# A change to a kernel

A Trainium2 kernel in raw Bass. Each change is traced through the code before it is run; then its result is given, and at the end why.

## The inputs

From the reference program:

~~~python
D_MODEL = 1024
BATCH = 1
SEQ = 256
DEPTH = 2
RET_HEADS = 4
RET_DK = 256
RET_DV = 512
RET_CHUNK = 128
ROPE_BASE = 10000.0
GN_EPS = 1e-5
NSA_HEADS = 16
NSA_KV_GROUPS = 2
NSA_HD = 64
CMP_LEN = 32
CMP_STRIDE = 16
CMP_HIDDEN = 256
SEL_BLOCK = 64
SEL_TOPK = 8
WINDOW = 512
NSA_Q_BLOCK = 64
FORCED_SCORE = 1e4
REL_BUCKETS = 32
REL_MAX_DIST = 128
FFN_HIDDEN = -(-8 * D_MODEL // (3 * 256)) * 256
EPS = 1e-6
NEG_INF = -1e30
SPLIT_SIZES = (RET_HEADS * RET_DK, RET_HEADS * RET_DK, RET_HEADS * RET_DV, RET_HEADS * RET_DV,
               NSA_HEADS * NSA_HD, 6 * NSA_KV_GROUPS * NSA_HD, 3 * NSA_HEADS, D_MODEL, D_MODEL)
C_IN = sum(SPLIT_SIZES)
CHUNK = 64
Q_BLOCK = 128
HEAD_DIM = 64
A_HEADS = 4
B_HEADS = 8
C_HEADS = 8
IDX_HEADS = 4
IDX_DIM = 64
TOPK_MAX = 256
N_BRANCHES = 3
D_FF = 4 * D_MODEL
PLE_DIM = 256
ROPE_THETA = 10000.0
A_QK = A_HEADS * 2 * HEAD_DIM
A_V = A_HEADS * 2 * HEAD_DIM
A_WIDTH = A_V
B_WIDTH = B_HEADS * HEAD_DIM
C_WIDTH = C_HEADS * HEAD_DIM
def setup_inputs(seed=0):
    out = dict(first_inputs(seed))
    for name, value in second_inputs(seed + 1).items():
        if name != "x":
            out[name + "_2"] = value
    return out
def setup_inputs(seed=0):
    import zlib
    import numpy as np
    out = dict(_drawn_inputs(seed))
    spreads = {}
    factors = {'norm_mix_g': 3.096,
     'cmp_pos_k': 8.0,
     'cmp_pos_v': 4.785,
     'norm_ffn_g': 3.227,
     'norm_final_g': 3.292,
     'a_q_norm_2': 2.772,
     'a_k_norm_2': 3.012,
     'a_lambda_2': 2.74,
     'c_q_norm_2': 8.0,
     'c_k_norm_2': 8.0,
     'idx_k_norm_2': 3.05,
     'ple_norm_2': 6.29}
    for name, (base, spread) in spreads.items():
        noise = np.random.default_rng([zlib.crc32(name.encode()), seed]).standard_normal(out[name].shape)
        drawn = base * np.exp(spread * noise) if base else spread * noise
        out[name] = __import__('jax').numpy.asarray(drawn.astype(out[name].dtype))
    for name, factor in factors.items():
        out[name] = (out[name] * factor).astype(out[name].dtype)
    return out
~~~

## The kernel

This version passes the check below. Parts that the changes do not touch are left out, as marked.

~~~python
from contextlib import ExitStack
import math
import numpy as np
# ... lines 4 to 9 stand in the diff
AX = mybir.AxisListType.X
P = 128
T = 256
D = 1024
KD = D // P
LAYERS = 2
# ... lines 16 to 21 stand in the diff
NC = (T - 32) // 16 + 1
FF = 2816
KF = FF // P
ACCS = 3
class Plan:
    def __init__(self, banks, ring):
        self.banks, self.ring, self.names, self.tiles, self.count, self.before = banks, ring, [], {}, 0, {}
    def add(self, name, tiles=0):
        self.before[name] = len(self.names)
        self.names.append(name)
        self.tiles[name] = list(range(self.count, self.count + tiles))
        self.count += tiles
    def n(self, name):
        return self.before[name]
    def bank(self, name):
        return self.before[name] % self.banks
    def units_of_bank(self, b):
# ... lines 39 to 44 stand in the diff
    for h in range(RH):
        p.add(f"qr{h}", 1)
# ... lines 47 to 76 left out
    for u in range(4):
        p.add(f"wo{u}", 1)
    p.add("norm2")
    for u in range(FF // W):
        p.add(f"fa{u}", 1)
# ... lines 82 to 88 stand in the diff
    0, 128, 256, 384, 512, 1024, 1536, 3072, 3073, 3074, 3075
C1 = 3083
def first_block(nc, outer, ring, x, x_in, w1, m1, c1, onehot, onehot_rev, flip_in, rel):
    plan = first_plan()
    UNITS = len(plan.names)
    with ExitStack() as ctx:
        def sb(name, shape):
# ... lines 96 to 122 stand in the diff
        work = sb("work", [P, 2 * 800 + 2 * 1024])
# ... lines 124 to 129 stand in the diff
        th = thb[:, 0:4, :].rearrange("p (b c) t -> p b (c t)", b=2)
        rstd = sb("rstd", [P, 2, T])
# ... lines 132 to 141 left out
        lga = ctx.enter_context(nc.psum_tensor("lga", [P, 512], F32))
        lgb = ctx.enter_context(nc.psum_tensor("lgb", [P, 512], F32))
# ... lines 144 to 154 left out
        loaded = [sem(f"tile_loaded{s}") for s in range(RING)]
        misc_in, con_in, x_in_s = sem("misc_loaded"), sem("con_loaded"), sem("x_loaded")
        row_out, bias_in, flipped, bias_set = sem("row_stored"), sem("bias_loaded"), sem("flipped"), sem("bias_set")
        tab_set, row_made, row_copied, cb_made, cb_copied = (sem(n) for n in (
            "tab_set", "row_made", "row_copied", "cb_made", "cb_copied"))
        unit_done = sem("unit_done")
        bank_read = [sem(f"bank_read{b}") for b in range(ACCS)]
        squares, h_ready, x_final = sem("squares"), sem("h_ready"), sem("x_final")
        rstd_ready, final_root = sem("rstd_ready"), sem("final_root")
        rot_added, wins_ready, gates_set = sem("rot_added"), sem("wins_ready"), sem("gates_set")
# ... lines 165 to 176 stand in the diff
            b = plan.bank(name)
            eng.wait_ge(bank_read[b], L * plan.units_of_bank(b) + plan.n(name) // ACCS + 1)
        block = ctx.enter_context(nc.Block())
        @block.sync
        def _(sp):
            sp.dma_start(x[:], x_in).then_inc(x_in_s, 16)
            sp.dma_start(con[:], c1).then_inc(con_in, 16)
            sp.dma_start(tab[0:32, :], rel).then_inc(con_in, 16)
            sp.dma_start(oh, onehot).then_inc(con_in, 16)
            sp.dma_start(ohr, onehot_rev).then_inc(con_in, 16)
            sp.dma_start(flip, flip_in).then_inc(con_in, 16)
            for L in range(LAYERS):
                if L:
                    sp.wait_ge(h_ready, L * 16)
                sp.dma_start(misc[:], m1[L]).then_inc(misc_in, 16)
                for name in plan.names:
# ... lines 193 to 204 stand in the diff
                            sp.wait_ge(row_copied, 1)
                            sp.dma_start(row_dram[:, :], rowb).then_inc(row_out, 16)
                            sp.wait_ge(row_out, 16)
                            sp.dma_start(biasr.rearrange("p (h n) -> p h n", h=NH),
# ... lines 209 to 211 left out
        def _(pe):
            mm = nc.tensor.matmul
            def begin(L, name):
                b, n = plan.bank(name), plan.n(name)
                before = L * plan.units_of_bank(b) + n // ACCS
                if before:
                    pe.wait_ge(bank_read[b], before)
                return acc[b]
            def tile(L, t):
                s = t % RING
                pe.wait_ge(loaded[s], 16 * (L * plan.tiles_of_slot(s) + t // RING + 1))
                return ring[:, s]
            def features(L, name, src, chunks=KD):
                ps = begin(L, name)
                ws = [tile(L, t) for t in plan.tiles[name]]
                for j in range(2):
                    for k in range(chunks):
# ... lines 229 to 234 stand in the diff
                for j in range(2):
                    for k in range(KD):
                        last = mm(ps[:, j, :], src[:, k, j * P:(j + 1) * P], w[:, k, :],
                                  start=(k == 0), stop=(k == KD - 1))
                last.then_inc(unit_done, 1)
            def norm(L, name, base):
                ps = begin(L, name)
                for k in range(KD):
                    if k % 2 == 0:
                        pe.wait_ge(squares, base + k // 2 + 1)
                    last = mm(ps[:, 0, :], m_one, sq[:, k, :], start=(k == 0), stop=(k == KD - 1))
                last.then_inc(unit_done, 1)
# ... lines 247 to 254 left out
            for L in range(LAYERS):
# ... lines 256 to 394 left out
                features(L, "wn3", on)
                var(3)
# ... lines 397 to 413 stand in the diff
                last = mm(acc[0][:, 0, :], m_one, sq[:, k, :], start=(k == 0), stop=(k == KD - 1))
            last.then_inc(unit_done, 1)
        @block.scalar
        def _(act):
            op = nc.scalar.activation
            def squares_of():
                for p in range(4):
                    yield p
                    op(sq[:, 2 * p:2 * p + 2, :], x[:, 2 * p:2 * p + 2, :], ACT.Square).then_inc(squares, 1)
# ... lines 423 to 427 left out
            for qt in range(2):
                src = (lga, lgb)[qt][:, 0:NC * NH].rearrange("p (n h) -> p h n", n=NC)
# ... lines 430 to 433 left out
            for L in range(LAYERS):
# ... lines 435 to 507 left out
                take_heads(3)
                square_devs(2)
# ... lines 510 to 523 stand in the diff
            op(rstd[:, 0, :], acc[0][:, 0, :], ACT.Sqrt, bias=con[:, C_EPS:C_EPS + 1]).then_inc(final_root, 1)
        @block.vector
        def _(dve):
            v = nc.vector
            links = [0]
            def linked(ins):
# ... lines 530 to 536 stand in the diff
                    v.scalar_tensor_tensor(out=h[:, k, :], in0=x[:, k, :], scalar=misc[:, gain + k:gain + k + 1],
                                           in1=rstd[:, 0, :], op0=ALU.mult, op1=ALU.mult).then_inc(h_ready, 1)
# ... lines 539 to 545 stand in the diff
                    if n >= 2:
                        dve.wait_ge(rot_added, L * 8 + n - 1)
# ... lines 548 to 563 left out
                first = gates[:, 0, :].rearrange("p (h b) -> p h b", b=3)[:, :, 0]
# ... lines 565 to 623 left out
                def take_nsa(u):
                    done(dve, L, f"wn{u}")
                    v.scalar_tensor_tensor(out=mix[:, 2 * u:2 * u + 2, :], in0=thb[:, 2 * u:2 * u + 2, :], scalar=1.0,
                                           in1=unit(f"wn{u}")[:], op0=ALU.add, op1=ALU.mult) \
                        .then_inc(read(f"wn{u}"), 1)
                for u in range(RH):
# ... lines 630 to 635 stand in the diff
                        dve.wait_ge(mix_ready, L * 4 + u - 1)
                    v.scalar_tensor_tensor(out=part[:, u % 2, :].rearrange("p (a t) -> p a t", a=2),
# ... lines 638 to 656 stand in the diff
            dve.wait_ge(final_root, 1)
            linked(v.reciprocal(rstd[:, 0, :], rstd[:, 0, :]))
# ... lines 659 to 664 left out
        def _(pool):
            g_ = nc.gpsimd
# ... lines 667 to 672 left out
            for L in range(LAYERS):
# ... lines 674 to 697 left out
                for u in range(RH):
# ... lines 699 to 701 left out
                    g_.tensor_tensor(G[:, 4 * u:4 * u + 4, :], G[:, 4 * u:4 * u + 4, :], dev[:, u % 2], ALU.mult) \
                        .then_inc(y_ready, 1)
                for u in range(4):
                    taken(pool, L, f"wr{u}")
# ... lines 706 to 711 stand in the diff
def weight_tiles(w):
    k, n = w.shape
    out = []
    for u in range(n // W):
# ... lines 716 to 778 left out
HID = 4 * D
KH = HID // P
TOP = 64
ACCS2 = 4
GONE = -3e38
QK_ITEMS = ("ik", "iq", "ck0", "ck1", "cq0", "cq1", "ak0", "ak1", "aq0", "aq1")
def second_plan():
# ... lines 786 to 823 left out
    for u in range(4):
        p.add(f"dn{u}", 4)
    p.add("norm3")
    for u in range(4):
        p.add(f"pg{u}", 1)
# ... lines 829 to 835 stand in the diff
E_ID, E_ONE, E_G1, E_G64, E_HEAD, E_ROT, E_TRI, E_NEG, E_CH, E_S01, E_SNEG, E_FREQ, E_EPS, E_EPS64 = \
# ... lines 837 to 842 left out
def second_block(nc, outer, ring, x, w2, m2, c2, pos, pt, out):
    plan = second_plan()
    UNITS = len(plan.names)
    with ExitStack() as ctx:
        def sb(name, shape, dt=F32):
            return ctx.enter_context(nc.sbuf_tensor("b_" + name, shape, dt))
        def sem(name):
# ... lines 850 to 882 stand in the diff
        sinb = sb("sinb", [P, T])
        posi = sb("posi", [P, T], I32)
        ang = mrg[:, 0, :]
        turn = mrg[:, 1:3, :]
# ... lines 887 to 900 left out
        loaded = [sem(f"tile_loaded{s}") for s in range(RING)]
        misc_in, con_in, p_in, out_stored = sem("misc_loaded"), sem("con_loaded"), sem("p_loaded"), sem("out_stored")
        unit_done = sem("unit_done")
        bank_read = [sem(f"bank_read{b}") for b in range(ACCS2)]
        angles, rope_set = sem("angles"), sem("rope_set")
        squares, h_ready, x_ple = sem("squares"), sem("h_ready"), sem("x_ple")
        qk_rstd, qk_out = sem("qk_rstd"), sem("qk_out")
        idx_done, rel_ready, chosen_ready, lam_exp = sem("idx_done"), sem("rel_ready"), sem("chosen"), sem("lam_exp")
        lam_in, lam_set = sem("lam_in"), sem("lam_set")
        z_done, ln_ready, z_read, sp_ready, zs_done, e_ready, a_ready, bo_done, yb_ready = (sem(n) for n in (
            "z_done", "ln_ready", "z_read", "sp_ready", "zs_done", "e_ready", "a_ready", "bo_done", "yb_ready"))
        c_lg, c_read, c_max, c_exp, c_coef, c_prob, c_tr, c_pt, c_av, yc_ready = (sem("c_" + n) for n in (
            "logits", "read", "max", "exp", "coef", "prob", "transposed", "probT", "values", "y"))
        a_lg, a_read, a_max, a_exp, a_coef, a_prob, a_tr, a_pt, a_av, a_raw, a_rstd, ya_ready = (
# ... lines 915 to 932 stand in the diff
            sp.dma_start(con[:], c2).then_inc(con_in, 16)
            sp.dma_start(posi[:], pos).then_inc(con_in, 16)
            for L in range(LAYERS):
# ... lines 936 to 944 stand in the diff
                            sp.wait_ge(h_ready, L * 24)
                            sp.wait_ge(x_ple, L * 4)
                        sp.dma_start(misc[:], m2[L]).then_inc(misc_in, 16)
                        sp.dma_start(pin[:], pt[L]).then_inc(p_in, 16)
            sp.wait_ge(x_ple, LAYERS * 4)
            sp.dma_start(out, x[:]).then_inc(out_stored, 16)
            sp.wait_ge(out_stored, 16)
        @block.tensor
        def _(pe):
            mm = nc.tensor.matmul
            def begin(L, name):
                b, n = plan.bank(name), plan.n(name)
                before = L * plan.units_of_bank(b) + n // ACCS2
                if before:
                    pe.wait_ge(bank_read[b], before)
                return acc[b]
            def tile(L, t):
                s = t % RING
                pe.wait_ge(loaded[s], 16 * (L * plan.tiles_of_slot(s) + t // RING + 1))
                return ring[:, s]
            def features(L, name, src, chunks=KD):
                ps = begin(L, name)
                ws = [tile(L, t) for t in plan.tiles[name]]
                for j in range(2):
                    for k in range(chunks):
# ... lines 970 to 975 stand in the diff
                for j in range(2):
                    for k in range(chunks):
                        last = mm(ps[:, j, :], w[:, k, at + j * P:at + (j + 1) * P], src[:, k, :],
                                  start=(k == 0), stop=(k == chunks - 1))
                last.then_inc(unit_done, 1)
# ... lines 981 to 988 left out
            def norm(L, name, base):
                ps = begin(L, name)
                for k in range(KD):
                    if k % 2 == 0:
                        pe.wait_ge(squares, base + k // 2 + 1)
                    last = mm(ps[:, 0, :], cmat(E_ONE), sq[:, k, :], start=(k == 0), stop=(k == KD - 1))
                last.then_inc(unit_done, 1)
# ... lines 996 to 1015 left out
            for L in range(LAYERS):
# ... lines 1017 to 1119 left out
                for n in range(AH + 2):
# ... lines 1121 to 1138 left out
                    if n >= 2:
                        m = n - 2
                        ps = begin(L, f"msa{m}")
                        pe.wait_ge(a_raw, L * AH + m + 1)
                        mm(ps[:, 0, :], cmat(E_HEAD), sqa[:, m % 2, :], start=True, stop=True).then_inc(unit_done, 1)
# ... lines 1144 to 1164 stand in the diff
        @block.scalar
        def _(act):
# ... lines 1167 to 1172 left out
            def squares_of():
                for p in range(4):
                    yield p
                    op(sq[:, 2 * p:2 * p + 2, :], x[:, 2 * p:2 * p + 2, :], ACT.Square).then_inc(squares, 1)
# ... lines 1177 to 1204 left out
            for L in range(LAYERS):
# ... lines 1206 to 1279 left out
                for n in range(AH + 2):
# ... lines 1281 to 1289 left out
                    if 1 <= n <= AH:
                        m, b = n - 1, (n - 1) % 2
                        act.wait_ge(a_tr, L * AH + n)
                        op(probT[:, b, :], tr[:, 0:384], ACT.Copy).then_inc(a_pt, 1)
# ... lines 1294 to 1297 left out
                        op(ya[:, m, :], avo[:, 0:T], ACT.Copy).then_inc(a_raw, 1)
                    if n >= 2:
                        m = n - 2
                        done(act, L, f"msa{m}")
                        if m >= 2:
                            act.wait_ge(ya_ready, L * AH + m - 1)
# ... lines 1304 to 1321 stand in the diff
        def _(dve):
            v = nc.vector
            links = [0]
            def linked(ins):
# ... lines 1326 to 1332 stand in the diff
                    v.scalar_tensor_tensor(out=h[:, k, :], in0=x[:, k, :], scalar=misc[:, gain + k:gain + k + 1],
                                           in1=rstd[:, :], op0=ALU.mult, op1=ALU.mult).then_inc(h_ready, 1)
# ... lines 1335 to 1368 left out
            for j, quarter in ((0, 0.0), (1, 0.25)):
# ... lines 1370 to 1379 left out
                ins = v.tensor_scalar(angs[:, j, :], angs[:, j, :], -3.1415925, 3.1415925, ALU.max, ALU.min)
                if j:
# ... lines 1382 to 1388 stand in the diff
                if L == 0:
                    dve.wait_ge(rope_set, 1)
# ... lines 1391 to 1455 left out
                for n in range(AH + 2):
# ... lines 1457 to 1474 left out
                        gated(L, f"bc{n}", 16 + 2 * n, n)
                    if n >= 2:
# ... lines 1477 to 1497 stand in the diff
                    v.scalar_tensor_tensor(out=pairs(part[:, u % 2, :]), in0=sg[:, 2 * u:2 * u + 2, :], scalar=1.0,
                                           in1=unit(f"pp{u}")[:], op0=ALU.add, op1=ALU.mult) \
# ... lines 1500 to 1504 left out
        def _(pool):
            g_ = nc.gpsimd
# ... lines 1507 to 1516 left out
            for L in range(LAYERS):
# ... lines 1518 to 1539 left out
                for n in range(AH):
# ... lines 1541 to 1547 left out
                    g_.tensor_tensor(aprob(0, b), aprob(0, b), aprob(1, b), ALU.add).then_inc(a_prob, 1)
                    u = n
                    taken(pool, L, f"bc{u}")
                    g_.tensor_tensor(mrg[:, 2 * u:2 * u + 2, :], mrg[:, 2 * u:2 * u + 2, :],
                                     pairs(part[:, u % 2, :]), ALU.add).then_inc(mrg_ready, 1)
                for u in range(4):
# ... lines 1554 to 1559 stand in the diff
    ik[:, 0:64] = ik[:, 64:128] = w[:, 4864:4928]
    out = weight_tiles(ik) + weight_tiles(w[:, 4608:4864])
# ... lines 1562 to 1611 left out
def program(nc, x, w1, m1, c1, onehot, onehot_rev, flip, rel, w2, m2, c2, pos, pt, out):
    with ExitStack() as outer:
        ring = outer.enter_context(nc.sbuf_tensor("ring", [P, RING, KD, W], F32))
# ... lines 1615 to 1617 left out
def kernel(**inputs):
# ... lines 1619 to 1622 left out
    first = [a[n] for n in ("w_in", "cmp_w1_k", "cmp_w1_v", "w_o_ret", "w_o_nsa", "w_out", "w_ffn_in", "w_ffn_out")]
# ... lines 1624 to 1652 left out
~~~

## The check

Each version is built for the chip and then run in the instruction-level simulator with its race detector on. The run must end, and the outputs must be finite and agree with the reference within bounds. A version can fail by a data race, a semaphore race, a deadlock, NaN or inf, wrong values, a read of memory that it has not written, or a refusal by the build. The simulator fills memory that was never written with NaN and refuses most reads of bytes that still belong to an earlier tile.

## Change 1, to the kernel above

~~~diff
--- before.py
+++ after.py
@@ -4,6 +4,7 @@
 import concourse.bass as bass
 from concourse import mybir
 F32 = mybir.dt.float32
+F32R = mybir.dt.float32r
 I32 = mybir.dt.int32
 ALU = mybir.AluOpType
 ACT = mybir.ActivationFunctionType
@@ -16,6 +17,7 @@
 W = 256
 TILE = KD * W
 RING = 6
+SPLIT = 2
 NEG = -1e30
 RH, RK, RV = 4, 256, 512
 NH, NG, HD = 16, 2, 64
@@ -39,6 +41,83 @@
         return sum(n % self.banks == b for n in range(len(self.names)))
     def tiles_of_slot(self, s):
         return sum(t % self.ring == s for t in range(self.count))
+    def last_user(self, t):
+        return [u for u in self.names if t in self.tiles[u]][-1]
+    def close(self, *phases):
+        self.phase, self.split, self.parts = {}, [], []
+        for n, (first, last) in enumerate(phases):
+            units = self.names[self.n(first):self.n(last) + 1]
+            tiles = [t for u in units for t in self.tiles[u]]
+            for i, t in enumerate(tiles):
+                self.phase[t] = (n, i, tiles)
+            self.split += tiles
+            self.parts += [t for u in units for t in self.tiles[u][:-1]]
+        return self
+class Halves:
+    def __init__(self, plan, ring, loaded, unit_done, sem):
+        self.plan, self.ring, self.loaded, self.unit_done = plan, ring, loaded, unit_done
+        self.high_done, self.low_done, self.part_done = sem("weights_high"), sem("weights_low"), sem("part_done")
+    def place(self, high, low):
+        self.high, self.low = high, low
+    def left(self, eng, L, t):
+        p = self.plan
+        if t in p.parts:
+            eng.wait_ge(self.part_done, L * len(p.parts) + p.parts.index(t) + 1)
+        else:
+            eng.wait_ge(self.unit_done, L * len(p.names) + p.n(p.last_user(t)) + 1)
+    def raw_read(self, eng, L, t):
+        eng.wait_ge(self.low_done, 2 * (L * len(self.plan.split) + self.plan.split.index(t) + 1))
+    def rows(self, t):
+        k = 6 if self.plan.last_user(t).startswith("fo") and t == self.plan.tiles[self.plan.last_user(t)][-1] else KD
+        return ((0, 4), (4, k))
+    def make_high(self, act, nc, L, ph, i):
+        tiles = next(v[2] for v in self.plan.phase.values() if v[0] == ph)
+        if i >= len(tiles):
+            return
+        t = tiles[i]
+        if i >= SPLIT:
+            self.left(act, L, tiles[i - SPLIT])
+        s = t % RING
+        act.wait_ge(self.loaded[s], 16 * (L * self.plan.tiles_of_slot(s) + t // RING + 1))
+        for a, b in self.rows(t):
+            nc.scalar.activation(self.high[ph][:, i % SPLIT, a:b, :], self.ring[:, s, a:b, :], ACT.Copy) \
+                .then_inc(self.high_done, 1)
+    def make_low(self, dve, nc, L, ph, i):
+        tiles = next(v[2] for v in self.plan.phase.values() if v[0] == ph)
+        if i >= len(tiles):
+            return
+        t = tiles[i]
+        for n, (a, b) in enumerate(self.rows(t)):
+            dve.wait_ge(self.high_done, 2 * (L * len(self.plan.split) + self.plan.split.index(t)) + n + 1)
+            nc.vector.tensor_tensor(self.low[ph][:, i % SPLIT, a:b, :], self.ring[:, t % RING, a:b, :],
+                                    self.high[ph][:, i % SPLIT, a:b, :].bitcast(F32), ALU.subtract) \
+                .then_inc(self.low_done, 1)
+    def wait_low(self, pe, L, t, n):
+        pe.wait_ge(self.low_done, 2 * (L * len(self.plan.split) + self.plan.split.index(t)) + n + 1)
+    def features(self, pe, nc, L, t, ps, operand, first=0, chunks=KD, ready=None):
+        ph, i, _ = self.plan.phase[t]
+        high, low = self.high[ph], self.low[ph]
+        hi, lo = operand
+        many = chunks > KD
+        for j in range(2):
+            for k in range(min(KD, chunks - first)):
+                if j == 0 and k % 4 == 0:
+                    self.wait_low(pe, L, t, k // 4)
+                if j == 0 and ready and k % 2 == 0:
+                    pe.wait_ge(ready[0], ready[1] + k // 2 + 1)
+                c = first + k
+                wh, wl = (w[:, i % SPLIT, k, j * P:(j + 1) * P] for w in (high, low))
+                nc.tensor.matmul(ps[:, j, :], wh, hi[:, c, :], start=(c == 0 and (j == 0 or not many)), stop=False)
+                nc.tensor.matmul(ps[:, j, :], wh, lo[:, c, :], start=False, stop=False)
+                last = nc.tensor.matmul(ps[:, j, :], wl, hi[:, c, :], start=False,
+                                        stop=(c == chunks - 1 and (j == 1 or not many)))
+        return last
+def overlay(nc, *tensors):
+    guards = [nc.sbuf_tensor(*t) for t in tensors]
+    found = [g.__enter__() for g in guards]
+    for g in reversed(guards):
+        g.__exit__(None, None, None)
+    return found
 def first_plan():
     p = Plan(ACCS, RING)
     p.add("norm1")
@@ -82,7 +161,7 @@
         p.add(f"fb{u}", 1)
     for u in range(4):
         p.add(f"fo{u}", 3)
-    return p
+    return p.close(("wo0", "fo3"))
 M_GATE, M_W2K, M_W2V, M_POSK, M_POSV, M_G1, M_G2 = 0, 384, 512, 640, 656, 672, 680
 M1 = 688
 C_ID, C_ONE, C_MEAN, C_VAR, C_COS, C_SIN, C_DT, C_ROW, C_EPS, C_EPS4, C_GF = \
@@ -96,27 +175,30 @@
             return ctx.enter_context(nc.sbuf_tensor(name, shape, F32))
         def sem(name):
             return outer.enter_context(nc.semaphore(name))
-        h = sb("h", [P, KD, T])
-        dev = h[:, :, :].rearrange("p (b c) t -> p b c t", b=2)
+        high_f, low_f, ffh, ffl, ah, al = overlay(
+            nc, ("high_f", [P, SPLIT, KD, W], F32R), ("low_f", [P, SPLIT, KD, W], F32R), ("ffh", [P, KF, T], F32R),
+            ("ffl", [P, KF + 2, T], F32R), ("ah", [P, KD, T], F32R), ("al", [P, KD, T], F32R))
         qk = sb("qk", [P, KF, T])
         qr = qk[:, 0:8, :]
         kr = qk[:, 8:16, :]
         sT = qk[:, 16:22, :].rearrange("p c t -> p (c t)").rearrange("p (h n) -> p h n", h=RH)
         vr = sb("vr", [P, 2, RH * RV])
+        G = sb("G", [P, 16, T])
+        raw = G[:, 0:4, :].rearrange("p (s g) t -> p s g t", s=2)
+        wins = G[:, 4:8, :].rearrange("p a b -> p (a b)")[:, 0:2 * NG * NC * 16] \
+            .rearrange("p (s g n a) -> p s g n a", s=2, g=NG, n=NC)
+        tha = sb("tha", [P, KD, T])
+        thb = sb("thb", [P, KD, T])
+        on = sb("on", [P, KD, T])
+        h = sb("h", [P, KD, T])
+        dev = h[:, :, :].rearrange("p (b c) t -> p b c t", b=2)
         qn = sb("qn", [P, KD, T])
         mix = qn
         ks = sb("ks", [P, 2, T])
         vs = sb("vs", [P, 2, W])
-        G = sb("G", [P, 16, T])
-        raw = G[:, 0:4, :].rearrange("p (s g) t -> p s g t", s=2)
-        wins = G[:, 4:8, :].rearrange("p a b -> p (a b)")[:, 0:2 * NG * NC * 16] \
-            .rearrange("p (s g n a) -> p s g n a", s=2, g=NG, n=NC)
         hid = sb("hid", [P, 2, 2, NG * NC])
         kc = sb("kc", [P, 16])
         vc = sb("vc", [P, P])
-        tha = sb("tha", [P, KD, T])
-        thb = sb("thb", [P, KD, T])
-        on = sb("on", [P, KD, T])
         bias = sb("bias", [P, NH, T])
         cbias = sb("cbias", [P, NH, 2, 16])
         gates = sb("gates", [P, 2, 48])
@@ -124,6 +206,9 @@
         prob = work[:, 0:1600].rearrange("p (b n) -> p b n", b=2)
         probT = work[:, 1600:3648].rearrange("p (b n) -> p b n", b=2)
         sq = work[:, 0:2048].rearrange("p (c t) -> p c t", c=KD)
+        htmp = sq
+        ft = work[:, 0:1024].rearrange("p (b n) -> p b n", b=2)
+        tf = work[:, 2048:3072].rearrange("p (b n) -> p b n", b=2)
         sqh = work[:, 0:2048].rearrange("p (b c t) -> p b c t", b=2, c=4)
         rot = work[:, 0:2048].rearrange("p (b k n) -> p b k n", b=2, k=2)
         part = work[:, 2048:3072].rearrange("p (b n) -> p b n", b=2)
@@ -165,12 +250,21 @@
         lg_done, lg_read, max_ready, exp_done, coef_ready, prob_ready, tr_done, pta, ptb, av_done, on_ready = (
             sem(n) for n in ("logits_done", "logits_read", "max_ready", "exp_done", "coef_ready", "prob_ready",
                              "transposed", "probT_a", "probT_b", "values_done", "on_ready"))
+        halves = Halves(plan, ring, loaded, unit_done, sem)
+        halves.place([high_f], [low_f])
+        high_a, low_a, ffh_ready, ffl_ready = (sem(n) for n in (
+            "operand_high", "operand_low", "ff_high", "ff_low"))
         tanh_g, dsq_ready, y_ready, mix_ready = (sem(n) for n in ("tanh_g", "dsq_ready", "y_ready", "mix_ready"))
         link = {e: sem(f"{e}_link") for e in ("dve", "act", "pool")}
         def unit(name):
             return acc[plan.bank(name)]
         def done(eng, L, name):
             eng.wait_ge(unit_done, L * UNITS + plan.n(name) + 1)
+        def raw_read(eng, L, t):
+            if t in plan.split:
+                halves.raw_read(eng, L, t)
+            else:
+                done(eng, L, plan.last_user(t))
         def read(name):
             return bank_read[plan.bank(name)]
         def taken(eng, L, name):
@@ -193,12 +287,9 @@
                     for j, t in enumerate(plan.tiles[name]):
                         s = t % RING
                         if t >= RING:
-                            last = next(u for u in plan.names if t - RING in plan.tiles[u])
-                            done(sp, L, last)
+                            raw_read(sp, L, t - RING)
                         elif L:
-                            before = max(v for v in range(plan.count) if v % RING == s)
-                            last = next(u for u in plan.names if before in plan.tiles[u])
-                            done(sp, L - 1, last)
+                            raw_read(sp, L - 1, max(v for v in range(plan.count) if v % RING == s))
                         k = 6 if name.startswith("fo") and j == 2 else KD
                         sp.dma_start(ring[:, s, 0:k, :].rearrange("p k n -> p (k n)"), w1[L, t, :, 0:k * W]).then_inc(loaded[s], 16)
                         if L == 0 and t == RING - 1:
@@ -229,6 +320,12 @@
                         last = mm(ps[:, j, :], ws[k // KD][:, k % KD, j * P:(j + 1) * P], src[:, k, :],
                                   start=(k == 0), stop=(k == chunks - 1))
                 last.then_inc(unit_done, 1)
+            def split_features(L, name, operand, chunks=KD, ready=None):
+                ps = begin(L, name)
+                tiles = plan.tiles[name]
+                for i, t in enumerate(tiles):
+                    last = halves.features(pe, nc, L, t, ps, operand, i * KD, chunks, ready)
+                    last.then_inc(unit_done if t == tiles[-1] else halves.part_done, 1)
             def tokens(L, name, src):
                 ps = begin(L, name)
                 w = tile(L, plan.tiles[name][0])
@@ -397,17 +494,15 @@
                 pe.wait_ge(y_ready, L * RH + 4)
                 for u in range(4):
                     features(L, f"wr{u}", G, 16)
-                pe.wait_ge(mix_ready, L * 4 + 4)
-                for u in range(4):
-                    features(L, f"wo{u}", mix)
+                for u in range(4):
+                    split_features(L, f"wo{u}", (ah, al), ready=None if u else (low_a, L * 8))
                 norm(L, "norm2", L * 8 + 4)
-                pe.wait_ge(h_ready, L * 16 + 16)
                 for u in range(FF // W):
-                    features(L, f"fa{u}", h)
-                    features(L, f"fb{u}", h)
-                taken(pe, L, f"fb{FF // W - 1}")
-                for u in range(4):
-                    features(L, f"fo{u}", qk, KF)
+                    split_features(L, f"fa{u}", (ah, al), ready=None if u else (low_a, L * 8 + 4))
+                    split_features(L, f"fb{u}", (ah, al))
+                pe.wait_ge(ffl_ready, (L + 1) * (FF // W))
+                for u in range(4):
+                    split_features(L, f"fo{u}", (ffh, ffl), KF)
             pe.wait_ge(bank_read[0], LAYERS * plan.units_of_bank(0))
             for k in range(KD):
                 pe.wait_ge(squares, LAYERS * 8 + k // 2 + 1)
@@ -510,14 +605,34 @@
                 head_root(2)
                 square_devs(3)
                 head_root(3)
+                for i in range(SPLIT):
+                    halves.make_high(act, nc, L, 0, i)
+                for p in range(4):
+                    act.wait_ge(mix_ready, L * 4 + p + 1)
+                    op(ah[:, 2 * p:2 * p + 2, :], mix[:, 2 * p:2 * p + 2, :], ACT.Copy).then_inc(high_a, 1)
                 for p in squares_of():
+                    halves.make_high(act, nc, L, 0, p + SPLIT)
                     taken(act, L, f"wo{p}")
                 root("norm2", L)
+                for p in range(4):
+                    act.wait_ge(h_ready, L * 16 + 8 + 2 * p + 2)
+                    op(ah[:, 2 * p:2 * p + 2, :], htmp[:, 2 * p:2 * p + 2, :], ACT.Copy).then_inc(high_a, 1)
+                def ff_high(u):
+                    taken(act, L, f"fb{u}")
+                    op(ffh[:, 2 * u:2 * u + 2, :], ft[:, u % 2, :].rearrange("p (a t) -> p a t", a=2), ACT.Copy) \
+                        .then_inc(ffh_ready, 1)
                 for u in range(FF // W):
+                    halves.make_high(act, nc, L, 0, 4 + 2 * u + SPLIT)
                     done(act, L, f"fa{u}")
                     if u >= 2:
                         taken(act, L, f"fb{u - 2}")
-                    op(th[:, u % 2, :], unit(f"fa{u}")[:], ACT.Silu).then_inc(read(f"fa{u}"), 1)
+                    op(tf[:, u % 2, :], unit(f"fa{u}")[:], ACT.Silu).then_inc(read(f"fa{u}"), 1)
+                    if u:
+                        ff_high(u - 1)
+                    halves.make_high(act, nc, L, 0, 5 + 2 * u + SPLIT)
+                ff_high(FF // W - 1)
+                for i in range(12):
+                    halves.make_high(act, nc, L, 0, 4 + 2 * (FF // W) + i + SPLIT)
             for p in squares_of():
                 taken(act, LAYERS - 1, f"fo{p}")
             act.wait_ge(unit_done, LAYERS * UNITS + 1)
@@ -530,7 +645,7 @@
                 links[0] += 1
                 ins.then_inc(link["dve"], 1)
                 dve.wait_ge(link["dve"], links[0])
-            def norm(L, name, gain):
+            def norm(L, name, gain, h):
                 taken(dve, L, name)
                 linked(v.reciprocal(rstd[:, 0, :], rstd[:, 0, :]))
                 for k in range(KD):
@@ -539,7 +654,7 @@
             dve.wait_ge(con_in, 80)
             for L in range(LAYERS):
                 dve.wait_ge(misc_in, 16 * (L + 1))
-                norm(L, "norm1", M_G1)
+                norm(L, "norm1", M_G1, h)
                 for n in range(8):
                     name = f"{'qk'[n // 4]}r{n % 4}"
                     done(dve, L, name)
@@ -630,6 +745,8 @@
                     deviations(u)
                     take_nsa(u)
                     head_rstd(u)
+                for i in range(SPLIT):
+                    halves.make_low(dve, nc, L, 0, i)
                 for u in range(4):
                     done(dve, L, f"wr{u}")
                     if u >= 2:
@@ -638,19 +755,34 @@
                                            in0=tha[:, 2 * u:2 * u + 2, :], scalar=1.0,
                                            in1=unit(f"wr{u}")[:], op0=ALU.add, op1=ALU.mult) \
                         .then_inc(read(f"wr{u}"), 1)
+                def low_halves(src, base):
+                    for p in range(4):
+                        dve.wait_ge(high_a, L * 8 + base + p + 1)
+                        c = slice(2 * p, 2 * p + 2)
+                        v.tensor_tensor(al[:, c, :], src[:, c, :], ah[:, c, :].bitcast(F32), ALU.subtract) \
+                            .then_inc(low_a, 1)
+                low_halves(mix, 0)
                 for u in range(4):
                     done(dve, L, f"wo{u}")
                     v.scalar_tensor_tensor(out=x[:, 2 * u:2 * u + 2, :], in0=unit(f"wo{u}")[:], scalar=0.5,
                                            in1=x[:, 2 * u:2 * u + 2, :], op0=ALU.mult, op1=ALU.add) \
                         .then_inc(read(f"wo{u}"), 1)
-                norm(L, "norm2", M_G2)
+                    halves.make_low(dve, nc, L, 0, u + SPLIT)
+                norm(L, "norm2", M_G2, htmp)
+                low_halves(htmp, 4)
                 for u in range(FF // W):
+                    halves.make_low(dve, nc, L, 0, 4 + 2 * u + SPLIT)
                     done(dve, L, f"fb{u}")
                     taken(dve, L, f"fa{u}")
-                    v.tensor_tensor(qk[:, 2 * u:2 * u + 2, :], unit(f"fb{u}")[:],
-                                    th[:, u % 2, :].rearrange("p (a t) -> p a t", a=2), ALU.mult) \
+                    if u >= 2:
+                        dve.wait_ge(ffl_ready, L * (FF // W) + u - 1)
+                    v.tensor_tensor(ft[:, u % 2, :].rearrange("p (a t) -> p a t", a=2), unit(f"fb{u}")[:],
+                                    tf[:, u % 2, :].rearrange("p (a t) -> p a t", a=2), ALU.mult) \
                         .then_inc(read(f"fb{u}"), 1)
-                for u in range(4):
+                    halves.make_low(dve, nc, L, 0, 5 + 2 * u + SPLIT)
+                for u in range(4):
+                    for i in range(3):
+                        halves.make_low(dve, nc, L, 0, 4 + 2 * (FF // W) + 3 * u + i + SPLIT)
                     done(dve, L, f"fo{u}")
                     v.tensor_tensor(x[:, 2 * u:2 * u + 2, :], unit(f"fo{u}")[:], x[:, 2 * u:2 * u + 2, :], ALU.add) \
                         .then_inc(read(f"fo{u}"), 1)
@@ -706,6 +838,11 @@
                     g_.tensor_tensor(mix[:, 2 * u:2 * u + 2, :], mix[:, 2 * u:2 * u + 2, :],
                                      part[:, u % 2, :].rearrange("p (a t) -> p a t", a=2), ALU.add) \
                         .then_inc(mix_ready, 1)
+                for u in range(FF // W):
+                    pool.wait_ge(ffh_ready, L * (FF // W) + u + 1)
+                    c = slice(2 * u, 2 * u + 2)
+                    g_.tensor_tensor(ffl[:, c, :], ft[:, u % 2, :].rearrange("p (a t) -> p a t", a=2),
+                                     ffh[:, c, :].bitcast(F32), ALU.subtract).then_inc(ffl_ready, 1)
 def chunked(w):
     k, n = w.shape
     return w.reshape(k // P, P, n).transpose(1, 0, 2)
@@ -829,7 +966,7 @@
     for u in range(4):
         p.add(f"pp{u}", 1 if u == 0 else 0)
         p.tiles[f"pp{u}"] = p.tiles["pp0"]
-    return p
+    return p.close(("wo0", "pg3"))
 N_IW, N_GAIN, N_SUB, N_LAM, N_G1, N_G2, N_G3, N_LINIT, N_LREST = 0, 32, 37, 38, 294, 302, 310, 318, 319
 M2 = 320
 GAIN_OF = {"ik": 0, "ck": 1, "cq": 2, "ak": 3, "aq": 4}
@@ -850,33 +987,38 @@
             return outer.enter_context(nc.semaphore("b_" + name))
         def pairs(ap):
             return ap.rearrange("p (a t) -> p a t", a=2)
-        h = sb("h", [P, KD, T])
+        high_f, low_f, hidh, hidl, _, al, ah = overlay(
+            nc, ("b_high_f", [P, SPLIT, KD, W], F32R), ("b_low_f", [P, SPLIT, KD, W], F32R),
+            ("b_hidh", [P, KH, T], F32R), ("b_hidl", [P, KH, T], F32R), ("b_gap", [P, 6, T], F32),
+            ("b_al", [P, KD, T], F32R), ("b_ah", [P, KD, T], F32R))
         qkv = sb("qkv", [P, 36, T])
         cq, ck, aq, ak, bq, bk = (qkv[:, 4 * i:4 * i + 4, :] for i in range(6))
         av, bv, cv = (qkv[:, 24 + 4 * i:28 + 4 * i, :].rearrange("p a b -> p (a b)")
                       .rearrange("p (j n) -> p j n", j=2) for i in range(3))
-        iq = sb("iq", [P, 2, T])
-        ik = sb("ik", [P, T])
-        iw = sb("iw", [P, 2, 4])
         gates = sb("gates", [P, 24, T])
         rel = gates[:, 0:6, :].rearrange("p a b -> p (a b)")
         sg = gates[:, 0:8, :]
         ya, yb, yc = (sb(f"y{c}", [P, 4, T]) for c in "abc")
         mrg = sb("mrg", [P, KD, T])
         qkw = sb("qkw", [P, 3, 2, 512])
-        score = sb("score", [P, 384])
-        mx8 = sb("mx8", [P, 2, 8])
-        chosen = sb("chosen", [P, 384])
         att = sb("att", [P, 4608])
+        h = sb("h", [P, KD, T])
         lnb = att[:, 0:768].rearrange("p (b n) -> p b n", b=2)
         spb = att[:, 768:1536].rearrange("p (b n) -> p b n", b=2)
         eb = att[:, 1536:2304].rearrange("p (b n) -> p b n", b=2)
         prob = att[:, 2304:3840].rearrange("p (b n) -> p b n", b=2)
         probT = att[:, 3840:4608].rearrange("p (b n) -> p b n", b=2)
-        sq = att[:, 0:2048].rearrange("p (c t) -> p c t", c=KD)
+        sq = htmp = att[:, 0:2048].rearrange("p (c t) -> p c t", c=KD)
         sqa = att[:, 0:512].rearrange("p (b n) -> p b n", b=2)
         rsa = att[:, 512:1024].rearrange("p (b n) -> p b n", b=2)
+        ft = att[:, 1024:2048].rearrange("p (b n) -> p b n", b=2)
         part = sb("part", [P, 2, 512])
+        iq = sb("iq", [P, 2, T])
+        ik = sb("ik", [P, T])
+        iw = sb("iw", [P, 2, 4])
+        score = sb("score", [P, 384])
+        mx8 = sb("mx8", [P, 2, 8])
+        chosen = sb("chosen", [P, 384])
         rstd = sb("rstd", [P, T])
         stat = sb("stat", [P, 2, 3, 4])
         cosb = sb("cosb", [P, T])
@@ -915,18 +1057,25 @@
             sem("a_" + n) for n in ("logits", "read", "max", "exp", "coef", "prob", "transposed", "probT", "values",
                                     "raw", "rstd", "y"))
         mrg_ready, relu_ready = sem("mrg_ready"), sem("relu_ready")
+        halves = Halves(plan, ring, loaded, unit_done, sem)
+        halves.place([high_f], [low_f])
+        high_a, low_a, hidh_ready, hidl_ready = (sem(n) for n in (
+            "operand_high", "operand_low", "hidden_high", "hidden_low"))
         link = {e: sem(f"{e}_link") for e in ("dve", "act", "pool")}
         def unit(name):
             return acc[plan.bank(name)]
         def done(eng, L, name):
             eng.wait_ge(unit_done, L * UNITS + plan.n(name) + 1)
+        def raw_read(eng, L, t):
+            if t in plan.split:
+                halves.raw_read(eng, L, t)
+            else:
+                done(eng, L, plan.last_user(t))
         def read(name):
             return bank_read[plan.bank(name)]
         def taken(eng, L, name):
             b = plan.bank(name)
             eng.wait_ge(bank_read[b], L * plan.units_of_bank(b) + plan.n(name) // ACCS2 + 1)
-        def last_user(t):
-            return [u for u in plan.names if t in plan.tiles[u]][-1]
         block = ctx.enter_context(nc.Block())
         @block.sync
         def _(sp):
@@ -936,9 +1085,9 @@
                 for t in range(plan.count):
                     s = t % RING
                     if t >= RING:
-                        done(sp, L, last_user(t - RING))
+                        raw_read(sp, L, t - RING)
                     elif L:
-                        done(sp, L - 1, last_user(max(v for v in range(plan.count) if v % RING == s)))
+                        raw_read(sp, L - 1, max(v for v in range(plan.count) if v % RING == s))
                     sp.dma_start(ring[:, s, :, :].rearrange("p k n -> p (k n)"), w2[L, t]).then_inc(loaded[s], 16)
                     if t == RING - 1:
                         if L:
@@ -970,6 +1119,12 @@
                         last = mm(ps[:, j, :], ws[k // KD][:, k % KD, j * P:(j + 1) * P], src[:, k, :],
                                   start=(k == 0), stop=(k == chunks - 1))
                 last.then_inc(unit_done, 1)
+            def split_features(L, name, operand, chunks=KD, ready=None):
+                ps = begin(L, name)
+                tiles = plan.tiles[name]
+                for i, t in enumerate(tiles):
+                    last = halves.features(pe, nc, L, t, ps, operand, i * KD, chunks, ready)
+                    last.then_inc(unit_done if t == tiles[-1] else halves.part_done, 1)
             def narrow(L, name, src, chunks, at):
                 ps = begin(L, name)
                 w = tile(L, plan.tiles[name][0]).rearrange("p k n -> p (k n)").rearrange("p (k n) -> p k n", k=chunks)
@@ -1144,21 +1299,17 @@
                 pe.wait_ge(ya_ready, (L + 1) * AH)
                 for u in range(4):
                     narrow(L, f"ba{u}", ya, 4, (u % 2) * W)
-                pe.wait_ge(mrg_ready, (L + 1) * 8)
-                for u in range(4):
-                    features(L, f"wo{u}", mrg)
+                for u in range(4):
+                    split_features(L, f"wo{u}", (ah, al), ready=None if u else (low_a, L * 12))
                 norm(L, "norm2", L * 12 + 4)
-                pe.wait_ge(h_ready, L * 24 + 16)
                 for u in range(HID // W):
-                    features(L, f"up{u}", h)
-                for u in range(HID // W - ACCS2, HID // W):
-                    taken(pe, L, f"up{u}")
-                for u in range(4):
-                    features(L, f"dn{u}", qkv, KH)
+                    split_features(L, f"up{u}", (ah, al), ready=None if u else (low_a, L * 12 + 4))
+                pe.wait_ge(hidl_ready, (L + 1) * (HID // W))
+                for u in range(4):
+                    split_features(L, f"dn{u}", (hidh, hidl), KH)
                 norm(L, "norm3", L * 12 + 8)
-                pe.wait_ge(h_ready, L * 24 + 24)
-                for u in range(4):
-                    features(L, f"pg{u}", h)
+                for u in range(4):
+                    split_features(L, f"pg{u}", (ah, al), ready=None if u else (low_a, L * 12 + 8))
                 pe.wait_ge(p_in, 16 * (L + 1))
                 for u in range(4):
                     narrow(L, f"pp{u}", pin, 2, u * W)
@@ -1304,18 +1455,42 @@
                         op(rsa[:, m % 2, :], unit(f"msa{m}")[:, 0, :], ACT.Sqrt, bias=con[:, E_EPS:E_EPS + 1]) \
                             .then_inc(read(f"msa{m}"), 1)
                 act.wait_ge(ya_ready, (L + 1) * AH)
+                for i in range(SPLIT):
+                    halves.make_high(act, nc, L, 0, i)
+                def high_halves(src, p):
+                    op(ah[:, 2 * p:2 * p + 2, :], src[:, 2 * p:2 * p + 2, :], ACT.Copy).then_inc(high_a, 1)
+                for p in range(4):
+                    act.wait_ge(mrg_ready, L * 8 + 4 + p + 1)
+                    high_halves(mrg, p)
                 for p in squares_of():
+                    halves.make_high(act, nc, L, 0, p + SPLIT)
                     taken(act, L, f"wo{p}")
                 root(L, "norm2")
+                for p in range(4):
+                    act.wait_ge(h_ready, L * 24 + 8 + 2 * p + 2)
+                    high_halves(htmp, p)
+                def hidden_high(u):
+                    taken(act, L, f"up{u}")
+                    op(hidh[:, 2 * u:2 * u + 2, :], pairs(ft[:, u % 2, :]), ACT.Copy).then_inc(hidh_ready, 1)
                 for u in range(HID // W):
+                    halves.make_high(act, nc, L, 0, 4 + u + SPLIT)
                     done(act, L, f"up{u}")
                     if u >= 2:
                         taken(act, L, f"up{u - 2}")
                     op(pairs(part[:, u % 2, :]), unit(f"up{u}")[:], ACT.Relu).then_inc(relu_ready, 1)
+                    if u:
+                        hidden_high(u - 1)
+                hidden_high(HID // W - 1)
                 for p in squares_of():
+                    for i in range(4):
+                        halves.make_high(act, nc, L, 0, 4 + HID // W + 4 * p + i + SPLIT)
                     taken(act, L, f"dn{p}")
                 root(L, "norm3")
-                for u in range(4):
+                for p in range(4):
+                    act.wait_ge(h_ready, L * 24 + 16 + 2 * p + 2)
+                    high_halves(htmp, p)
+                for u in range(4):
+                    halves.make_high(act, nc, L, 0, 20 + HID // W + u + SPLIT)
                     done(act, L, f"pg{u}")
                     op(sg[:, 2 * u:2 * u + 2, :], unit(f"pg{u}")[:], ACT.Tanh, scale=0.5).then_inc(read(f"pg{u}"), 1)
         @block.vector
@@ -1326,7 +1501,7 @@
                 links[0] += 1
                 ins.then_inc(link["dve"], 1)
                 dve.wait_ge(link["dve"], links[0])
-            def norm(L, name, gain):
+            def norm(L, name, gain, h):
                 taken(dve, L, name)
                 linked(v.reciprocal(rstd[:, :], rstd[:, :]))
                 for k in range(KD):
@@ -1382,7 +1557,7 @@
                     ins.then_inc(angles, 1)
             for L in range(LAYERS):
                 dve.wait_ge(misc_in, 16 * (L + 1))
-                norm(L, "norm1", N_G1)
+                norm(L, "norm1", N_G1, h)
                 l4 = misc[:, N_LAM:N_LAM + 256].rearrange("p (a b d) -> p a b d", a=2, b=2)
                 linked(v.tensor_tensor(lamp[:], l4[:, :, 0, :], l4[:, :, 1, :], ALU.mult))
                 v.tensor_reduce(lam[:, 0:2], lamp[:], AX, ALU.add).then_inc(lam_in, 1)
@@ -1477,21 +1652,40 @@
                         head_norm(L, n - 2)
                 for u in range(4):
                     gated(L, f"ba{u}", 2 * u, 4 + u)
+                    if u < SPLIT:
+                        halves.make_low(dve, nc, L, 0, u)
+                def low_halves(src, base):
+                    for p in range(4):
+                        dve.wait_ge(high_a, L * 12 + base + p + 1)
+                        c = slice(2 * p, 2 * p + 2)
+                        v.tensor_tensor(al[:, c, :], src[:, c, :], ah[:, c, :].bitcast(F32), ALU.subtract) \
+                            .then_inc(low_a, 1)
+                low_halves(mrg, 0)
                 for u in range(4):
                     done(dve, L, f"wo{u}")
                     v.scalar_tensor_tensor(out=x[:, 2 * u:2 * u + 2, :], in0=unit(f"wo{u}")[:], scalar=0.5,
                                            in1=x[:, 2 * u:2 * u + 2, :], op0=ALU.mult, op1=ALU.add) \
                         .then_inc(read(f"wo{u}"), 1)
-                norm(L, "norm2", N_G2)
+                    halves.make_low(dve, nc, L, 0, u + SPLIT)
+                norm(L, "norm2", N_G2, htmp)
+                low_halves(htmp, 4)
                 for u in range(HID // W):
                     dve.wait_ge(relu_ready, L * (HID // W) + u + 1)
-                    v.tensor_tensor(qkv[:, 2 * u:2 * u + 2, :], pairs(part[:, u % 2, :]), unit(f"up{u}")[:], ALU.mult) \
+                    if u >= 2:
+                        dve.wait_ge(hidl_ready, L * (HID // W) + u - 1)
+                    v.tensor_tensor(pairs(ft[:, u % 2, :]), pairs(part[:, u % 2, :]), unit(f"up{u}")[:], ALU.mult) \
                         .then_inc(read(f"up{u}"), 1)
-                for u in range(4):
+                    halves.make_low(dve, nc, L, 0, 4 + u + SPLIT)
+                for u in range(4):
+                    for i in range(4):
+                        halves.make_low(dve, nc, L, 0, 4 + HID // W + 4 * u + i + SPLIT)
                     done(dve, L, f"dn{u}")
                     v.tensor_tensor(x[:, 2 * u:2 * u + 2, :], unit(f"dn{u}")[:], x[:, 2 * u:2 * u + 2, :], ALU.add) \
                         .then_inc(read(f"dn{u}"), 1)
-                norm(L, "norm3", N_G3)
+                norm(L, "norm3", N_G3, htmp)
+                low_halves(htmp, 8)
+                for u in range(4):
+                    halves.make_low(dve, nc, L, 0, 20 + HID // W + u + SPLIT)
                 for u in range(4):
                     done(dve, L, f"pp{u}")
                     taken(dve, L, f"pg{u}")
@@ -1554,6 +1748,11 @@
                     taken(pool, L, f"ba{u}")
                     g_.tensor_tensor(mrg[:, 2 * u:2 * u + 2, :], mrg[:, 2 * u:2 * u + 2, :],
                                      pairs(part[:, u % 2, :]), ALU.add).then_inc(mrg_ready, 1)
+                for u in range(HID // W):
+                    pool.wait_ge(hidh_ready, L * (HID // W) + u + 1)
+                    c = slice(2 * u, 2 * u + 2)
+                    g_.tensor_tensor(hidl[:, c, :], pairs(ft[:, u % 2, :]), hidh[:, c, :].bitcast(F32), ALU.subtract) \
+                        .then_inc(hidl_ready, 1)
 def second_weights(i, w_in, w_br_a, w_br_b, w_br_c, w_out, w_up, w_down, w_gate, w_proj):
     w = w_in[i]
     ik = np.zeros((D, W), np.float32)
~~~

### Trace

1. The diff, in order.
- `F32R`, `SPLIT = 2`: new dtype and constant.
- `Plan.last_user/close`, `Halves`, `overlay`: new helpers. They split weight tiles into a high and a low half in two slots, with semaphores `weights_high`, `weights_low` and `part_done`.
- First block SBUF: `high_f, low_f, ffh, ffl, ah, al` are overlaid on reordered `qk, vr, G, tha, thb, on, h, qn`. `htmp`, `ft` and `tf` are views of `work`.
- First block queues: SP waits go through `raw_read`; PE uses `split_features` for wo, fa, fb, fo; ACT makes highs; DVE makes lows; Pool makes `ffl`.
- Second block SBUF: `high_f, low_f, hidh, hidl, gap, al, ah` are overlaid on `qkv, gates, ya, yb, yc, mrg, qkw, att, h`. `htmp` is `sq`, and `ft` is `att[:, 1024:2048]`.
- Second block queues: the same scheme for wo, up, dn, pg, with Pool making `hidl`.

2. `overlay` enters its tensors and exits them, so the tensors allocated next take the same bytes. First block, in fp32 words per partition: high 0–4096, low 4096–8192, ffh (22·256) 8192–13824, ffl (24·256) 13824–19968, ah 19968–22016, al 22016–24064. The owners: qk 0–5632, vr 5632–9728, G 9728–13824, tha 13824–15872, thb –17920, on –19968, h –22016, qn –24064. So `ah` is `h`, `al` is `mix`, `ffh` covers G and the end of vr, and `ffl` covers tha/thb/on exactly.

3. Does the first block write a half over live data? `make_high` 0 and 1 stand after `head_root(3)`, behind PE's var(3). The qk and vr readers earlier on PE are in left-out lines, but head 3's deviations depend on them. `al[c] = mix[c] - ah[c]` is an in-place subtract of identical elements, after `high_a` shows ACT has read that pair. `ffh` is written after fb0, which PE issues after wr, the last reader of G. `ffl` follows it, when DVE has used tha and thb. Layer 1's `h` is written after norm1, behind fo3. That closes.

4. Views of `work`: `htmp` is written after norm2's root, so PE has read `sq`. `ft` at u=0 follows `low_halves(htmp, 4)`, whose `high_a` waits cover ACT's reads. At u=2 the wait is `ffl_ready >= 1`, Pool's read of u=0. At u=10 it is 9, for u=8. The last squares write `sq` after fo0, which stands behind all 11 `ffl_ready`. Closed.

5. Can the slots deadlock in the first block? Split indices: wo 0–3, fa/fb 4–25, fo 26–37. DVE's `make_low` 0 before the wr loop needs high 0, which needs wo0's tile loaded. That load follows the tile six earlier, which is wr1's first since wr has two tiles per unit. wr0 and wr1 need only banks read earlier (`take_nsa(3)` frees wn3's) and `y_ready`, already possible. wr3 needs wr0 read, which DVE does next. For fo: high 28 waits for `part_done` of 26, high 29 for 27, high 30 for unit fo0; DVE makes 28, 29, 30 before `done(fo0)`, and fo0 needs only 26–28. DVE's last trip reaches 37; 38 returns. No cycle there.

6. PSUM bits: in fo and dn, j=1 starts without `start`. The Trainium skill's PSUM page says a `first_mm` clears the bits of the whole 2 KiB bank, and a later matmul without it overwrites where the bit is clear. `ps` is 2·256 fp32, one bank, and `start` falls only on c=0, j=0. The sums are right. For fo's last tile, rows (0,4) and (4,6) match 22−16 = 6 chunks and waits at k=0 and 4.

7. Second block layout, in words: high 0–4096, low 4096–8192, hidh (32·256) 8192–16384, hidl 16384–24576, gap 1536 to 26112, al 26112–28160, ah 28160–30208. Owners: qkv 36·256 = 9216, so 0–9216; gates 6144 to 15360; ya, yb, yc 3·1024 to 18432; mrg 2048 to 20480; qkw 3·2·512 = 3072 to 23552; att 4608 to 28160; h to 30208. `ah` is `h`, and `al` is att 2560–4608. But `hidl` ends at 24576 while att begins at 23552: hidl chunks 28–31 are att words 0–1024. Those are `sq` chunks 0–3, and also `htmp` chunks 0–3.

8. Is `htmp` of norm2 dead when Pool writes hidl chunks 28, 29 (u=14)? Those come after up14, behind `low_a`, so yes. `ft` at att 1024–2048 lies under the gap and is untouched by hidl.

9. Is hidl dead when norm3's squares are written? PE runs `for u in range(4): split_features(L, f"dn{u}", (hidh, hidl), KH)`, and every dn unit reads `lo[:, c, :]` for c = 0–31. ACT runs `for p in squares_of():` with body `make_high(... 4 + HID // W + 4 * p + i + SPLIT)` and `taken(act, L, f"dn{p}")`, then on resuming writes `sq[:, 2p:2p+2, :]`. At p=0: highs 22–25, where high 25 waits for tile 23, dn0's last; then dn0's bank read by DVE; then `Square` into sq chunks 0 and 1, att 0–512, hidl chunks 28 and 29. dn1 has still to read those chunks in its fourth tile (index 27), as have dn2 and dn3.

10. Could another wait hold that write until dn3 ends? High 25 waits for dn0 only. `taken(dn0)` is DVE's read of dn0, placed before dn1's. No wait between them names dn1 or later. In fact dn1's fourth tile needs high 27, which ACT makes in the p=1 body, after the `Square` of p=0. So dn1 always reads squares of x in place of hidl chunks 28 and 29. ACT's p=1 write hits chunks 30 and 31 while dn2 and dn3 remain.

11. On the detector's terms: the `Square` write against dn0's read is ordered through DVE. Against dn1's reads, `high_done` to `low_done` leads forward and may order the write before the fourth-tile reads. For p=1, the write of chunks 30 and 31 is likewise ahead of dn2's. The harm is then overwritten data where ordered. Is there an unordered pair? dn1's fourth tile waits at k=0 for low 27's first half. High 27 is made in the p=1 body, before `taken(dn1)` and before p=1's `Square`. So dn1's reads of chunks 30, 31 against p=1's write are ordered by the unit. Every printed pair found so far is ordered, with wrong contents.

12. Remaining neighbours: p=2 and p=3 write sq chunks 4–7, att 1024–2048, outside hidl. `al` for pg is written after norm3; `ah` likewise. DVE's norm3 `htmp` follows PE's norm3. Indices end at 39 for both engines, with no cycle seen.

13. The fault certain on every schedule is the overlap of hidl chunks 28–31 with `sq`: dn1 to dn3 multiply the high weights by squares of x instead of low halves around 1e-4 of the hidden values. The squares are finite and initialised, and each write is ordered before the later reads by the high/low chain, so the forecast is finite wrong values rather than a race report.

Verdict before the run: it gives wrong values (chance of passing: 5 in 100).

### Result

The version read memory that it had not written, or went out of bounds.

~~~text
RuntimeError: Attempt to read data for sbuf tensor b_hidl (id: 39) accessed memory that's potentially conflicting with
  - b_att (line 985, 
~~~

## Trying a fix

Steps 7, 9 and 10 found this fault: b_hidl ends at word 24576, b_att starts at 23552, and norm3's squares precede dn1's last read. The message, cut after line 985, names that pair. Repair: 1024 dead words before att, with the gap moved alike; waiting for dn3 would block later weights_high.

~~~diff
--- before.py
+++ after.py
@@ -990,5 +990,5 @@
         high_f, low_f, hidh, hidl, _, al, ah = overlay(
             nc, ("b_high_f", [P, SPLIT, KD, W], F32R), ("b_low_f", [P, SPLIT, KD, W], F32R),
-            ("b_hidh", [P, KH, T], F32R), ("b_hidl", [P, KH, T], F32R), ("b_gap", [P, 6, T], F32),
+            ("b_hidh", [P, KH, T], F32R), ("b_hidl", [P, KH, T], F32R), ("b_gap", [P, 2688], F32),
             ("b_al", [P, KD, T], F32R), ("b_ah", [P, KD, T], F32R))
         qkv = sb("qkv", [P, 36, T])
@@ -1002,4 +1002,7 @@
         mrg = sb("mrg", [P, KD, T])
         qkw = sb("qkw", [P, 3, 2, 512])
+        iq = sb("iq", [P, 2, T])
+        ik = sb("ik", [P, T])
+        score = sb("score", [P, 384])
         att = sb("att", [P, 4608])
         h = sb("h", [P, KD, T])
@@ -1014,8 +1017,5 @@
         ft = att[:, 1024:2048].rearrange("p (b n) -> p b n", b=2)
         part = sb("part", [P, 2, 512])
-        iq = sb("iq", [P, 2, T])
-        ik = sb("ik", [P, T])
         iw = sb("iw", [P, 2, 4])
-        score = sb("score", [P, 384])
         mx8 = sb("mx8", [P, 2, 8])
         chosen = sb("chosen", [P, 384])
~~~

iq, ik and score add 512 + 256 + 384 = 1152 words, so att starts at 24704, beyond hidl's end at 24576. A gap of 2688 words puts al at 27264 and ah at 29312, exactly h. The total allocation is unchanged. The three tensors are likely dead by the up units and fully rewritten in layer 1; left-out lines could contradict that. Another overlap or race hidden by the first failure is the remaining risk. Chance of passing: 77 in 100.

The patched version passed the check.

The pass confirms that `hidl` ending at word 24576, below `att` at 24704, removes the refusal; the patched version was not run on a chip. It cures the fault, adds no wait and keeps the split. The cause says "1024 dead words before att"; 1024 is the overlap, and the patch moves 1152 words. That `iq`, `ik` and `score` are dead there was a guess at left-out lines. The three hunks were tested only together.

## Why change 1 failed

The deciding rule is in the check's text, "refuses most reads of bytes that still belong to an earlier tile". Here the last write before dn1's read goes through the other tensor's name, so the later read is refused although waits order the two.

Before the change the dn units read the hidden values from `qkv`, which shared no bytes with `sq`. The squares' writes to `sq` therefore needed no order after the operand reads of dn1 to dn3. By the code a chip would be harmed: those units would multiply squares of `x` as low halves.

The trace in hindsight. Steps 7, 9 and 10 hold. Step 13 went wrong in turning them into an outcome: "the forecast is finite wrong values rather than a race report". It weighed only a race against wrong values and assumed that initialised bytes may be read through any tensor laid over them. The refusal named in the check was enough to give the result shown, since it stops the run before outputs are compared.

Step 13's "around 1e-4 of the hidden values" rests on nothing printed. The trace named no second fault, and the pass of the patched version showed none.

To carry over. When tensors are overlaid by address, add up both layouts and, for each shared range, follow the last writer's tensor name up to each later read. In this check most reads through one tensor after a write through another are refused before wrong values can show, even if the two are ordered.
